# A change to a kernel

A Trainium2 kernel in raw Bass. Each change is traced through the code before it is run; then its result is given, and at the end why.

## The inputs

From the reference program:

~~~python
D_MODEL = 1024
BATCH = 1
SEQ = 256
DEPTH = 2
DEC_BATCH = 8
DEC_SEQ = 1
PAST_LEN = 2048
PAGE_SIZE = 128
N_EVEN = (DEPTH + 1) // 2
N_ODD = DEPTH // 2
ALPHA = (2 * DEPTH) ** 0.25
BETA = (8 * DEPTH) ** -0.25
LN_EPS = 1e-5
MIX_WIDTH = D_MODEL
A_HEADS = 4
A_DK = 128
A_DV = 128
A_WIDTH = A_HEADS * A_DV
A_CHUNK = 64
B_WIDTH = MIX_WIDTH - A_WIDTH
POOL_SIZES = (2, 4, 8, 16)
B_GROUPS = len(POOL_SIZES)
B_GW = B_WIDTH // B_GROUPS
POOL_CTX = max(POOL_SIZES) - 1
IN_A_WIDTH = 2 * A_HEADS * A_DK + 2 * A_WIDTH + B_WIDTH
C_HEADS = 16
C_KV_HEADS = 2
C_GROUP = C_HEADS // C_KV_HEADS
C_HD = 64
WINDOW = 128
C_SCALE = C_HD ** -0.5
IN_C_WIDTH = (C_HEADS + 2 * C_KV_HEADS) * C_HD
N_MEM = 256
M_HEADS = 4
M_HD = D_MODEL // M_HEADS
M_SCALE = M_HD ** -0.5
PEER_HEADS = 8
N_KEYS = 128
N_EXPERTS = N_KEYS * N_KEYS
PEER_DQ = 256
PEER_TOPK = 16
PEER_BLOCK = 128
kernel_name = 'hybrid_hgrn2_pool_swa_peer_step'
F32 = jnp.float32
~~~

The reference program's inputs, by name, type and shape:

~~~text
x_prompt: float32 [1, 256, 1024]
x_sample: float32 [8, 1, 1024]
mem_prompt: float32 [1, 256, 1024]
state_hgrn: float32 [1, 8, 4, 128, 128]
state_pool: float32 [1, 8, 15, 512]
cache_swa_k: float32 [1, 8, 128, 2, 64]
cache_swa_v: float32 [1, 8, 128, 2, 64]
cache_mem_k: float32 [2, 8, 256, 4, 256]
cache_mem_v: float32 [2, 8, 256, 4, 256]
w_in_a: float32 [1, 1024, 2560]
hgrn_gamma: float32 [2, 512]
hgrn_norm_g: float32 [1, 512]
pool_w: float32 [1, 4, 128, 128]
pool_scale: float32 [1, 512]
w_out_a: float32 [1, 1024, 1024]
w_in_c: float32 [1, 1024, 1280]
attn_sinks: float32 [1, 16]
w_out_c: float32 [1, 1024, 1024]
mem_wq: float32 [2, 1024, 1024]
mem_wkv: float32 [2, 1024, 2048]
mem_wo: float32 [2, 1024, 1024]
peer_wq: float32 [2, 1024, 2048]
peer_subkeys: float32 [2, 8, 2, 128, 128]
peer_u: float32 [2, 16384, 1024]
peer_v: float32 [2, 16384, 1024]
ln_g: float32 [2, 3, 1024]
ln_b: float32 [2, 3, 1024]
~~~

## The kernel

This version passes the check below. Parts that the changes do not touch are left out, as marked.

~~~python
from contextlib import ExitStack
import concourse.bass as bass
from concourse import mybir
F32 = mybir.dt.float32
F32R = mybir.dt.float32r
F16 = mybir.dt.float16
U32 = mybir.dt.uint32
ALU = mybir.AluOpType
ACT = mybir.ActivationFunctionType
AX = mybir.AxisListType.X
P = 128
D = 1024
DC = D // P
TP = 256
TS = 8
T = TP + TS
# ... lines 17 to 22 left out
CHUNK = 64
# ... lines 24 to 26 left out
KV = 2
HEADS_C = 16
HD = 64
MH = 4
MHD = 256
NMEM = 256
PH = 8
TOPK = 16
NKEYS = 128
LOWEST = -3.0e38
SLOTS = 4
HC = DC // 2
KEYS_LATER = 3
C_ID, C_ONE, C_MEAN, C_HEAD, C_IOTA = (n * P for n in range(5))
# ... lines 41 to 46 left out
        step = Step(nc, io, top)
        for layer in range(LAYERS):
# ... lines 49 to 61 left out
class Step:
    def __init__(self, nc, io, top):
        self.nc, self.io = nc, io
        self.sb = lambda name, shape, dt=F32, ctx=top: ctx.enter_context(nc.sbuf_tensor(name, shape, dt))
# ... lines 66 to 69 left out
        self.own, operand_hi = self.pair("sample_own_rows", [P, DC * T], "operand_hi", [P, DC, T])
        self.mixed, operand_lo = self.pair("mixed_T", [P, DC, T], "operand_lo", [P, DC, T])
        self.operand = (operand_hi, operand_lo)
        self.later = None
        self.squares, self.slab_hi = self.pair("squares", [P, DC, T], "slab_hi", [P, 2, DC, P])
        self.ps = top.enter_context(nc.psum_tensor("banks", [P, 8, 512], F32))
# ... lines 76 to 89 left out
        self.count = {"vector": 0, "scalar": 0, "gpsimd": 0}
# ... lines 91 to 95 left out
        for layer in range(LAYERS):
# ... lines 97 to 113 left out
    ident = property(lambda s: s.const[:, C_ID:C_ID + P])
# ... lines 115 to 121 left out
    def sem(self, name):
        s = self.nc.alloc_semaphore(name)
        self.layer_sems.append(s)
        return s
# ... lines 126 to 129 left out
    def link(self, engine, name, instruction, wait=True):
        sem = {"vector": self.vector_done, "scalar": self.scalar_done, "gpsimd": self.gpsimd_done}[name]
        self.count[name] += 1
        instruction.then_inc(sem, 1)
        if wait:
            engine.wait_ge(sem, self.count[name])
    def store(self, engine, dst, src):
        self.stores += 1
        engine.dma_start(dst, src).then_inc(self.stored, 16)
# ... lines 139 to 146 left out
    def load_until(self, sp, end):
        for n in range(self.loaded, min(end, len(self.slabs))):
            _, _, src, k = self.slabs[n]
            self.slot_free(sp, n)
            sp.dma_start(self.ring[:, n % SLOTS, :], src[k]).then_inc(self.slab_ready[n % SLOTS], 16)
        self.loaded = max(self.loaded, min(end, len(self.slabs)))
# ... lines 153 to 161 left out
        self.mem_k = self.sb(f"mem_k_T{layer}", [P, DC, NMEM], ctx=ctx)
        self.mem_v = self.sb(f"mem_v{layer}", [P, NMEM // P, D], ctx=ctx)
# ... lines 164 to 168 left out
        self.cache_ready = [self.sem(f"cache_{w}_ready{layer}") for w in "kv"]
# ... lines 170 to 172 left out
    def store_result(self):
        nc, io = self.nc, self.io
        with nc.Block("result", no_gpsimd_drain=True) as block:
            @block.sync
            def _(sp):
                sp.wait_ge(self.stored, 16 * self.stores)
# ... lines 179 to 181 left out
def split_high(step, act, n):
    nc, k = step.nc, step.split_number[n]
    step.wait_slab(act, n)
    for g in range(2):
# ... lines 186 to 190 left out
        cs = slice(g * HC, (g + 1) * HC)
        nc.scalar.activation(step.slab_hi[:, (k + 1) % 2, cs], step.slab(n)[:, cs], ACT.Copy).then_inc(step.slab_hi_ready, 1)
def split_low(step, engine, n, halves):
    nc, k = step.nc, step.split_number[n]
    for g in halves:
        cs = slice(g * HC, (g + 1) * HC)
        engine.wait_ge(step.slab_hi_ready, 2 * k + g + 1)
        (nc.gpsimd if engine is nc.gpsimd else nc.vector).tensor_tensor(
            step.ring_lo[:, n % SLOTS, cs], step.slab(n)[:, cs], step.slab_hi[:, (k + 1) % 2, cs].bitcast(F32),
            ALU.subtract).then_inc(step.slab_lo_ready[g], 1)
# ... lines 201 to 207 stand in the diff
    out = step.ps[:, bank, 0:width]
# ... lines 209 to 216 stand in the diff
        if c == HC - 1:
            last.then_inc(step.half_product_done, 1)
        if between is not None and c == between[0]:
            between[1]()
    last.then_inc(step.product_done, 1)
# ... lines 222 to 229 stand in the diff
        self.tag = tag = f"{'mixer' if which == 0 else 'cross'}_{layer}"
        self.sub = layer * 3 + which
        part = lambda n, k: room[:, n * T:(n + k) * T]
# ... lines 233 to 235 left out
        self.columns = room[:, (DC + 4) * T:(DC + 4) * T + 2 * count].rearrange("p (k w) -> p k w", w=2)
        self.mixed_hi = step.sem(f"mixed_chunk_hi_ready_{tag}")
        self.mixed_lo = step.sem(f"mixed_chunk_split_{tag}")
# ... lines 239 to 250 left out
        self.read = step.sem(f"query_chunk_read_{tag}")
        self.corrected = step.sem(f"query_chunk_corrected_{tag}")
    bank = staticmethod(lambda k: (k + 3) % QUERY_BANKS)
# ... lines 254 to 257 left out
    def tensor(self, pe):
        step, nc = self.step, self.step.nc
# ... lines 260 to 263 left out
            nc.tensor.matmul(mean, step.mean_d, self.total, start=True, stop=False)
            pe.wait_ge(self.res, DC)
            nc.tensor.matmul(mean, step.mean_d, step.x[:, DC - 1, :], start=False, stop=True).then_inc(self.mean, 1)
# ... lines 267 to 273 stand in the diff
                pe.wait_ge(self.read, k - QUERY_BANKS + 1)
            product(step, pe, self.query + k, self.bank(k), self.scaled_lo if k == 0 else None, later, TX,
                    (3, mean_product) if k == 0 else None)
# ... lines 277 to 280 left out
                last.then_inc(self.var, 1)
    def scalar(self, act, result, scale, after):
        step, nc = self.step, self.step.nc
# ... lines 284 to 290 stand in the diff
        if not self.split:
            split_high(step, act, self.base + 1)
# ... lines 293 to 314 left out
        nc.scalar.activation(step.rstd[:], step.ps[:, VAR_BANK, 0:T], ACT.Sqrt, bias=step.eps).then_inc(self.std, 1)
# ... lines 316 to 326 left out
        columns(self.count - 2)
        columns(self.count - 1)
        while done < self.count:
# ... lines 330 to 332 left out
    def corrected_before(n):
        return 2 if n < 6 else min(2 * (n - 4), n - 2)
# ... lines 335 to 347 stand in the diff
            split_low(step, dve, self.base + 1, (1,))
        scaled = lambda j: (dve.wait_ge(self.scaled_hi, j + 1),
                            nc.vector.scalar_tensor_tensor(out=step.later[:, 1, j, 0:T], in0=step.x[:, j, :], scalar=self.g(j),
                                                           in1=step.later[:, 0, j, 0:T].bitcast(F32), op0=ALU.mult,
                                                           op1=ALU.subtract).then_inc(self.scaled_lo, 1))
        for j in range(DC):
# ... lines 354 to 358 left out
            nc.vector.scalar_tensor_tensor(out=step.x[:, j, :], in0=step.x[:, j, :], scalar=ALPHA,
                                           in1=step.ps[:, j % 3, 0:T], op0=ALU.mult, op1=ALU.add).then_inc(self.res, 1)
# ... lines 361 to 364 left out
        for j in range(DC):
            nc.vector.tensor_tensor(step.x[:, j, :], step.x[:, j, :], mean, ALU.subtract).then_inc(self.centred, 1)
# ... lines 367 to 369 left out
        nc.vector.reciprocal(step.rstd[:], step.rstd[:]).then_inc(self.rstd_ready, 1)
# ... lines 371 to 395 left out
    def gpsimd(self, pool):
        step, nc = self.step, self.step.nc
        x = step.x
        for j in range(DC + self.count):
            if j >= self.split:
                split_low(step, pool, self.base + j, (0,))
            c = j - 2
            if 1 <= c < DC - 1:
# ... lines 404 to 406 left out
                nc.gpsimd.tensor_tensor(self.total, self.total if c >= 2 else x[:, 0, :], x[:, c, :],
                                        ALU.add).then_inc(self.added, 1)
        slabs_split(step, pool, self.query + self.count - 1)
# ... lines 410 to 416 stand in the diff
    with nc.Block(f"out_mixer_{layer}", no_gpsimd_drain=True) as block:
        @block.sync
        def _(sp):
            sp.wait_ge(step.stored, 16 * step.stores)
            for j in range(2 * DC):
                step.load_until(sp, fold.base + j + 1 + SLOTS)
                if j >= KEYS_LATER and j - KEYS_LATER < TS:
                    step.load_cache(sp, layer, 0, j - KEYS_LATER)
        @block.tensor
        def _(pe):
            fold.tensor(pe)
        @block.scalar
        def _(act):
            fold.scalar(act, result, scale, nothing)
        @block.vector
        def _(dve):
            fold.vector(dve, result, scale, nothing)
        @block.gpsimd
        def _(pool):
            fold.gpsimd(pool)
    step.used += 2 * DC
def out_and_peer_query(step, layer, big, qT, keys, keys_ready):
    nc, io = step.nc, step.io
    NQ = 2 * PH
    L = f"_{layer}"
    flat = big[:].rearrange("p n t -> p (n t)")
    fold = Fold(step, layer, 1, NQ, flat)
    step.rstd = flat[:, 16 * T:17 * T]
    xh, xl = step.operand
    result = lambda k: qT[:, k, :]
    with nc.Block(f"out_cross_{layer}", no_gpsimd_drain=True) as block:
# ... lines 448 to 451 left out
        def _(sp):
            for j in range(DC + NQ):
                step.load_until(sp, fold.base + j + 1 + SLOTS)
                if j == DC:
                    sp.dma_start(keys, io["subkeys"][layer]).then_inc(keys_ready, 16)
        @block.tensor
        def _(pe):
            fold.tensor(pe)
        @block.scalar
        def _(act):
            def normed(n):
                j = n - 1
                if 0 <= j < DC:
                    act.wait_ge(s_x, j + 1)
                    nc.scalar.activation(step.x[:, j, :], step.x[:, j, :], ACT.Identity, scale=fold.g(j),
                                         bias=fold.b(j)).then_inc(s_n, 1)
                    act.wait_ge(s_n, j + 1)
                    nc.scalar.activation(xh[:, j, :], step.x[:, j, :], ACT.Copy).then_inc(s_xh, 1)
            fold.scalar(act, result, 1.0, normed)
        @block.vector
        def _(dve):
            def scaled_and_low(n):
                if n < DC:
                    nc.vector.tensor_tensor(step.x[:, n, :], step.x[:, n, :], step.rstd[:], ALU.mult).then_inc(s_x, 1)
                j = n - 2
                if 0 <= j < DC:
                    dve.wait_ge(s_xh, j + 1)
                    nc.vector.tensor_tensor(xl[:, j, :], step.x[:, j, :], xh[:, j, :].bitcast(F32), ALU.subtract)
            fold.vector(dve, result, 1.0, scaled_and_low)
        @block.gpsimd
        def _(pool):
            fold.gpsimd(pool)
    step.used += DC + NQ
class MemoryProducts:
    def __init__(self, step, layer, base, mem, bank):
        self.step, self.base, self.mem, self.bank_of = step, base, mem, bank
        self.values_T = None
        self.read = step.sem(f"memory_chunk_copied{layer}")
        self.copied = step.sem(f"memory_value_chunk_copied{layer}")
        self.turned = step.sem(f"memory_value_chunk_transposed{layer}")
    def bank(self, k):
        return self.step.ps[:, self.bank_of + k % 2, :]
    def product(self, pe, k):
        if k >= 2:
            pe.wait_ge(self.read, k - 1)
        product(self.step, pe, self.base + k, self.bank_of + k % 2, None, self.mem, NMEM)
    def transpose(self, pe, k):
        if k < DC:
            return
        nc = self.step.nc
        pe.wait_ge(self.copied, k - DC + 1)
        for m in range(NMEM // P):
            last = nc.tensor.transpose(self.bank(k)[:, NMEM + m * P:NMEM + (m + 1) * P],
                                       self.values_T[:, k % 2, m * P:(m + 1) * P], self.step.ident)
        last.then_inc(self.turned, 1)
    def copy(self, act, k):
        step, nc = self.step, self.step.nc
# ... lines 509 to 516 left out
        step, nc = self.step, self.step.nc
# ... lines 518 to 521 left out
def hgrn_pool_mixer(step, layer):
    nc, io, ps = step.nc, step.io, step.ps
    H4 = HEADS_A
    NP, NS = H4 * TP, H4 * TS
    base = step.used
    with ExitStack() as ctx:
        def sb(name, shape, c=ctx, dt=F32):
            return step.sb(name, shape, dt, ctx=c)
# ... lines 530 to 550 left out
        rows = sb("sample_value_key_rows", [NS, 2, P])
# ... lines 552 to 554 left out
        NB = 3
# ... lines 556 to 598 left out
        memory = MemoryProducts(step, layer, base + 20, (mem_hi, mem_lo), 4)
        memory.values_T = values_T
# ... lines 601 to 620 left out
            def _(sp):
                for g, cs in enumerate(x_halves):
                    sp.dma_start(step.x[:, cs], io["x"][:, cs]).then_inc(x_ready[g], 16)
                step.load_until(sp, base + 2)
                for dst, name in ((gam, "gamma"), (ng, "norm_g"), (psc, "pool_scale")):
                    sp.dma_start(dst[:], io[name]).then_inc(params, 16)
                step.load_until(sp, base + SLOTS)
                sp.dma_start(step.const[:], io["const"]).then_inc(step.constants_ready, 16)
                sp.dma_start(step.ln[:], io["ln"]).then_inc(step.constants_ready, 16)
                step.load_until(sp, base + 21 + SLOTS)
                sp.wait_ge(step.constants_ready, 32)
# ... lines 632 to 797 left out
        base = step.used
        with ExitStack() as c1, nc.Block("mixer_attention", no_gpsimd_drain=True) as block:
# ... lines 800 to 1031 left out
            def _(pool):
# ... lines 1033 to 1053 left out
                for g in range(H4):
# ... lines 1055 to 1057 left out
                    dst, without = wins[g % 2], g % 2
# ... lines 1059 to 1073 left out
            def _(dve):
# ... lines 1075 to 1148 left out
                for b in range(2):
                    dve.wait_ge(s_sd, b + 1)
                    link(nc.vector.reciprocal(sq[:, half_of(b)], sq[:, half_of(b)]))
                    link(nc.vector.tensor_tensor(out_h[:, half_of(b)], ps[:, 2 + b, :], sq[:, half_of(b)], ALU.mult))
                    for h in (2 * b, 2 * b + 1):
                        gated(h, slice(0, TP), h * TP, (h + 1) * TP)
                dve.wait_ge(s_sd, 3)
                link(nc.vector.reciprocal(sq_s[:], sq_s[:]))
                link(nc.vector.tensor_tensor(by_fours(out_h[:, NP:NP + NS]), sample_T, by_fours(sq_s[:]), ALU.mult))
# ... lines 1158 to 1163 stand in the diff
    with ExitStack() as ctx:
        def sb(name, shape, c=ctx, dt=F32):
            return step.sb(name, shape, dt, ctx=c)
        kT = sb("window_k_T", [P, KV, T])
        vt = sb("window_v", [P, 2, KV, P])
        vs = sb("window_v_sample", [TS, KV, P])
        kx = sb("sample_k_T", [P, TS, KV, P])
        vx = sb("sample_v", [P, TS, KV, P])
        snk = sb("sinks", [P, HEADS_C + 1])
        nsnk = sb("negative_sinks", [P, HEADS_C + 1])
# ... lines 1174 to 1177 left out
        windows_ready = step.sem("sample_windows_ready")
        PAIRS = TS * KV
        own_q = sb("sample_own_queries1", [P, PAIRS, 32])
        own_p = sb("sample_own_probabilities", [P, PAIRS, 32])
        s_own = step.sem("sample_own_operands_ready")
        s_k = step.sem("sample_key_column_ready")
        s_vrow = step.sem("sample_value_row_stored")
        with nc.Block("window_in", no_gpsimd_drain=True) as block:
# ... lines 1186 to 1189 left out
            def _(sp):
                step.load_until(sp, base + 12 + SLOTS)
            @block.gpsimd
            def _(pool):
                for dst, name in ((snk[:], "sinks"), (mem[:], "mem")):
                    pool.dma_start(dst, io[name]).then_inc(late, 16)
                for j in range(1, 14):
                    split_low(step, pool, base + j, (0,))
                slabs_split(step, pool, base + 13)
            @block.vector
            def _(dve):
                for j in range(1, 14):
                    split_low(step, dve, base + j, (1,))
                    if j >= 10:
                        cs = slice(2 * (j - 10), 2 * (j - 9))
                        dve.wait_ge(s_mh, j - 9)
                        nc.vector.tensor_tensor(mem_lo[:, cs], mem[:, cs], mem_hi[:, cs].bitcast(F32), ALU.subtract)
            @block.tensor
            def _(pe):
                for j in range(1, 12):
                    if j >= 4:
                        pe.wait_ge(s_cp, j - 3)
                    product(step, pe, base + j, j % 4)
            @block.scalar
            def _(act):
                split_high(step, act, base + 1)
                for j in range(12):
                    split_high(step, act, base + j + 2)
                    if j >= 8:
                        cs = slice(2 * (j - 8), 2 * (j - 7))
                        act.wait_ge(late, 32)
                        nc.scalar.activation(mem_hi[:, cs], mem[:, cs], ACT.Copy).then_inc(s_mh, 1)
                    act.wait_ge(step.product_done, step.product_count(base + j))
                    if j < 8:
                        bank = ps[:, j % 4 if j else TokenNorm.FIRST_BANK, 0:T]
                        ins = nc.scalar.activation(step.q[:, j, :], bank, ACT.Copy, scale=HD ** -0.5)
                    elif j < 10:
                        ins = nc.scalar.activation(kT[:, j - 8, :], ps[:, j % 4, 0:T], ACT.Copy)
                    else:
                        ins = nc.scalar.activation(v_T[:, j - 10, :], ps[:, j % 4, 0:T], ACT.Copy)
                    ins.then_inc(s_cp, 1)
        step.used += 12
        base = step.used
        with ExitStack() as c1, nc.Block("window_prompt", no_gpsimd_drain=True) as block:
            NB = 3
# ... lines 1235 to 1237 left out
            den = sb("denominators", [P, NB, 2], c1)
            esk = sb("sink_terms", [P, NB, 2], c1)
            s_s = step.sem("window_scores_ready")
            s_mk = step.sem("window_scores_masked")
            s_m = step.sem("window_maxima_ready")
            s_e = step.sem("window_exp_ready")
            s_p = step.sem("window_probabilities_ready")
            s_t = step.sem("window_transposed")
            s_pt = step.sem("window_transposed_copied")
            s_o = step.sem("window_output_ready")
# ... lines 1248 to 1253 stand in the diff
            @block.gpsimd
            def _(pool):
                for dst, name in ((kx[:, :, :, 0:P - 1], "window_k"), (vx[0:P - 1], "window_v")):
                    pool.dma_start(dst, io[name]).then_inc(windows_ready, 16)
                step.link(pool, "gpsimd", nc.gpsimd.memset(own_q[:], 0.0))
                nc.gpsimd.memset(own_p[:], 0.0).then_inc(s_own, 1)
                pool.wait_ge(s_own, 1)
                for e in range(2):
                    rows = slice(e * HD, (e + 1) * HD)
                    for kv in range(KV):
                        own = bass.AP(own_q, 40 * kv + 4 * e, [own_q[:].ap[0], [128, TS // 2], [80, 2], [1, 4]])
                        nc.gpsimd.tensor_copy(own[rows], step.q[rows, 4 * kv:4 * kv + 4, TP:T].rearrange(
                            "p j (a b) -> p a b j", b=2)).then_inc(s_own, 1)
                        pool.wait_ge(s_own, 2 + 2 * e + kv)
                nc.gpsimd.tensor_copy(kx[:, :, :, P - 1], kT[:, :, TP:T].rearrange("p k b -> p b k")).then_inc(s_k, 1)
                pool.wait_ge(s_k, 1)
# ... lines 1270 to 1272 left out
            @block.sync
            def _(sp):
                sp.wait_ge(s_vc, 2 * KV)
# ... lines 1276 to 1282 stand in the diff
                    e, j, kv = h % 2, h // 2, h // (HEADS_C // KV)
                    rows = slice(e * HD, (e + 1) * HD)
                    if h >= 2:
                        pe.wait_ge(s_mk, h - 1)
                    nc.tensor.matmul(ps[:, h % 2, 0:P], step.q[rows, j, 0:P], kT[rows, kv, 0:P], start=True, stop=True)
                    nc.tensor.matmul(ps[:, h % 2, P:3 * P], step.q[rows, j, P:TP], kT[rows, kv, 0:TP], start=True,
                                     stop=True).then_inc(s_s, 1)
                def transposes(h):
                    pe.wait_ge(s_p, h + 1)
                    if h >= 2:
                        pe.wait_ge(s_pt, h - 1)
                    for k in range(3):
                        last = nc.tensor.transpose(ps[:, 2 + h % 2, k * P:(k + 1) * P], sc[:, h % NB, k * P:(k + 1) * P],
                                                   step.ident)
                    last.then_inc(s_t, 1)
                def values(h):
                    kv = h // (HEADS_C // KV)
                    pe.wait_ge(s_vc, 2 * KV)
                    pe.wait_ge(s_pt, h + 1)
                    if h >= 2:
                        pe.wait_ge(s_oc, h - 1)
                    bank = ps[:, 4 + h % 2, :]
                    nc.tensor.matmul(bank[:, 0:P], vt[:, 0, kv, :], pt[:, h % 2, 0:P], start=True, stop=True)
# ... lines 1306 to 1311 stand in the diff
                for kv in range(KV):
                    for t, (a, b) in enumerate(((0, P), (P, TP), (TP, T))):
# ... lines 1314 to 1325 stand in the diff
                values(HEADS_C - 1)
            @block.vector
            def _(dve):
                link = lambda ins, wait=True: step.link(dve, "vector", ins, wait)
                dve.wait_ge(late, 32)
                link(nc.vector.tensor_scalar(nsnk[:], snk[:], -1.0, None, ALU.mult))
                def head_scores(h):
                    b = h % NB
                    dve.wait_ge(s_s, h + 1)
                    if h >= NB:
                        dve.wait_ge(s_t, h - NB + 1)
                    nc.vector.tensor_tensor(sc[:, b, :], ps[:, h % 2, 0:3 * P], step.masks, ALU.add).then_inc(s_mk, 1)
# ... lines 1338 to 1341 left out
                    nc.vector.tensor_scalar(neg[:, b, :], neg[:, b, :], nsnk[:, h:h + 1], None, ALU.min).then_inc(s_m, 1)
                def head_rest(h):
                    b = h % NB
                    dve.wait_ge(s_e, h + 1)
                    link(nc.vector.tensor_tensor(den[:, b, :], den[:, b, :], esk[:, b, :], ALU.add))
                    link(nc.vector.reciprocal(den[:, b, :], den[:, b, :]))
                    for t, (lo, hi) in enumerate(QK):
                        last = nc.vector.tensor_scalar(sc[:, b, lo:hi], sc[:, b, lo:hi], den[:, b, t:t + 1], None, ALU.mult)
                    last.then_inc(s_p, 1)
                def head_out(h):
                    e = h % 2
# ... lines 1353 to 1366 stand in the diff
            def _(act):
                def head_exp(h):
                    b = h % NB
                    act.wait_ge(s_m, h + 1)
                    if h >= NB:
                        act.wait_ge(s_p, h - NB + 1)
                    for t, (lo, hi) in enumerate(QK):
                        nc.scalar.activation(sc[:, b, lo:hi], sc[:, b, lo:hi], ACT.Exp, bias=neg[:, b, t:t + 1],
                                             accum_out=den[:, b, t:t + 1])
                    nc.scalar.activation(esk[:, b, :], neg[:, b, :], ACT.Exp, bias=snk[:, h:h + 1]).then_inc(s_e, 1)
                def head_copy(h):
                    act.wait_ge(s_t, h + 1)
# ... lines 1379 to 1384 stand in the diff
                        for kv in range(KV):
                            act.wait_ge(s_vT, kv + 1)
                            nc.scalar.activation(vt[:, :, kv, :], ps[:, 4 + kv, 0:TP].rearrange("p (a b) -> p a b", a=2),
                                                 ACT.Copy).then_inc(s_vc, 1)
# ... lines 1389 to 1471 stand in the diff
    L = f"_{layer}"
    ck, cv = step.cache
    NR = P // MH
    with ExitStack() as ctx:
        own = step.own[:, 0:TS * MH * 2 * NR]
        own_row = bass.AP(step.own, 0, [step.own[:].ap[0], [MH * 2 * NR + 1, TS], [2 * NR, MH], [NR, 2]])
        with ExitStack() as c1, nc.Block("cross_attention" + L, no_gpsimd_drain=True) as block:
            room = step.squares[:].rearrange("p c t -> p (c t)")
            pr = room[:, 0:4 * NMEM].rearrange("p (a b m) -> p a b m", a=2, b=2)
            pt = room[:, 4 * NMEM:4 * NMEM + 4 * TP].rearrange("p (a b t) -> p a b t", a=2, b=2)
            sm = step.sb("cross_small" + L, [P, 2, 2, 2], ctx=c1)
            ss = step.sb("cross_sample_p" + L, [P, NMEM], ctx=c1)
# ... lines 1484 to 1486 left out
            s_s = step.sem("cross_scores_ready" + L)
            s_m = step.sem("cross_maxima_ready" + L)
            s_e = step.sem("cross_exp_ready" + L)
            s_p = step.sem("cross_probabilities_ready" + L)
            s_t = step.sem("cross_transposed" + L)
            s_pt = step.sem("cross_transposed_copied" + L)
            s_o = step.sem("cross_output_ready" + L)
            s_oc = step.sem("cross_output_copied" + L)
# ... lines 1495 to 1498 left out
            def _(sp):
                for b in range(TS):
                    step.load_cache(sp, layer, 1, b)
            @block.gpsimd
            def _(pool):
                nc.gpsimd.memset(own, 0.0).then_inc(s_zero, 1)
                for j in range(DC):
                    nc.gpsimd.tensor_tensor(step.x[:, j, :], step.x[:, j, :], step.rstd[:], ALU.mult).then_inc(s_xn, 1)
                for j in range(DC):
                    pool.wait_ge(s_xn, j + 1)
                    nc.gpsimd.tensor_scalar(step.x[:, j, :], step.x[:, j, :], step.ln[:, layer * 3, 0, j:j + 1],
                                            step.ln[:, layer * 3, 1, j:j + 1], ALU.mult, ALU.add)
                pool.wait_ge(s_zero, 1)
            s_sm = step.sem("cross_sample_maxima_ready" + L)
            s_se = step.sem("cross_sample_exp_ready" + L)
            s_sp = step.sem("cross_sample_probabilities_ready" + L)
            s_st = step.sem("cross_sample_probabilities_transposed" + L)
            s_sy = step.sem("cross_sample_probabilities_copied" + L)
            s_so = step.sem("cross_sample_output_copied" + L)
            s_sot = step.sem("cross_sample_output_transposed" + L)
            @block.tensor
            def _(pe):
# ... lines 1521 to 1549 left out
                def left(b, h, c):
                    col = ((b * MH + h) * 2 + c) * NR
                    return own[:, col:col + NR]
                def sample_scores(b):
# ... lines 1554 to 1678 left out
    nc, io, ps = step.nc, step.io, step.ps
# ... lines 1680 to 1682 left out
        rows = step.sb("decoded_expert_rows" + L, [P, 2, TOPK // 2], U32, ctx=ctx)
# ... lines 1684 to 1697 left out
GROUP = 4
PIECES = 2
# ... lines 1700 to 1707 left out
def peer_up(step, layer, big, qT, scratch, keys_ready, row_index, row_gate, ahead):
    nc, io, ps = step.nc, step.io, step.ps
    L = f"_{layer}"
    base = step.used
    ub = step.slabs[base][1]
    keys = scratch[:, 0:2 * PH * P].rearrange("p (k n) -> p k n", n=P)
    xh, xl = step.operand
# ... lines 1715 to 1723 left out
    NB = 3
    GBANKS = 5
    iota = ps[:, 7, 0:P]
    with ExitStack() as c1, nc.Block("peer_up" + L, no_gpsimd_drain=True) as block:
# ... lines 1728 to 1733 left out
        rows = step.sb("one_hot_gates" + L, [P, NB, PIECES, GROUP, P], F16, ctx=c1)
# ... lines 1735 to 1746 left out
        s_e = step.sem("gate_exp_ready" + L)
# ... lines 1748 to 1765 left out
        def _(sp):
            with sp.Fori(1, NKEYS // SLOTS) as i:
                for s in range(SLOTS):
                    sp.wait_ge(step.u_product, half_done(SLOTS * i + s - SLOTS, 1))
                    sp.dma_start(step.ring[:, s, :], io["u"][layer * P + SLOTS * i + s]).then_inc(step.slab_ready[s], 16)
            step.loaded = base + NKEYS
            step.load_until(sp, base + NKEYS + SLOTS)
# ... lines 1773 to 1775 left out
        def _(pool):
            def split(i, s):
                for g in range(2):
                    pool.wait_ge(s_hi, 2 * (SLOTS * i + s) + g + 1)
                    buf = (2 * s + g) % 4
                    nc.gpsimd.tensor_tensor(step.ring_lo[:, s, g * HC:(g + 1) * HC, :],
                                            step.slab(s)[:, g * HC:(g + 1) * HC, :], hi[:, buf].bitcast(F32),
                                            ALU.subtract).then_inc(step.u_split, 1)
            with pool.Fori(0, NKEYS // SLOTS) as i:
                for s in range(SLOTS):
                    split(i, s)
            pool.wait_ge(step.u_split, 2 * (ub + NKEYS))
# ... lines 1788 to 1932 left out
        def _(dve):
# ... lines 1934 to 1944 left out
            def route(t, heads, score, chosen):
                NQ, H = 2 * heads, slice(0, heads)
# ... lines 1947 to 2083 left out
def peer_down(step, layer, big, row_index, row_gate, ahead):
    nc, io, ps = step.nc, step.io, step.ps
    L = f"_{layer}"
    base = step.used
    vb = step.slabs[base][1]
    HALF = D // 2
    NG = TOPK // 2
    NB = 4
    room = step.squares[:].rearrange("p c t -> p (c t)")
    dense = room[:, 0:NKEYS * TS]
    own = room[:, 1536:1536 + NG * 32].rearrange("p (j n) -> p j n", n=32)
# ... lines 2095 to 2123 left out
        s_own = step.sem("own_columns_ready" + L)
        s_val = step.sem("decoded_values_added" + L)
        s_part = step.sem("decoded_parts_copied" + L)
        s_ys = step.sem("decoded_output_ready" + L)
        s_xt = step.sem("x_tokens_transposed" + L)
        s_xc = step.sem("x_tokens_copied" + L)
# ... lines 2130 to 2136 left out
        def _(sp):
            sp.wait_ge(s_y, 2)
            sp.wait_ge(s_dense, 1)
            sp.dma_start(step.hidden, dense).then_inc(s_out, 16)
            with sp.Fori(1, NKEYS // SLOTS) as i:
                for s in range(SLOTS):
                    sp.wait_ge(step.v_split, 2 * (vb + SLOTS * i + s + 1 - SLOTS))
                    sp.dma_start(step.ring[:, s, :], io["v"][layer * P + SLOTS * i + s]).then_inc(step.slab_ready[s], 16)
            step.loaded = base + NKEYS
            step.load_until(sp, base + NKEYS + SLOTS)
            norm.sync(sp)
# ... lines 2148 to 2327 left out
        self.step, self.layer, self.z, self.small, self.next_slab = step, layer, z, small, next_slab
# ... lines 2329 to 2356 left out
        step = self.step
# ... lines 2358 to 2363 left out
        step, nc, z = self.step, self.step.nc, self.z
        xh, xl = step.operand
        link = lambda ins: step.link(dve, "vector", ins)
# ... lines 2367 to 2409 left out
        step, nc, z = self.step, self.step.nc, self.z
# ... lines 2411 to 2435 left out
        xh, xl = step.operand
# ... lines 2437 to 2450 left out
        step, nc, z = self.step, self.step.nc, self.z
        xh, xl = step.operand
# ... lines 2453 to 2477 left out
        step, nc = self.step, self.step.nc
        xh, xl = step.operand
# ... lines 2480 to 2518 left out
def kernel(**inputs):
# ... lines 2520 to 2546 left out
    for layer in range(LAYERS):
# ... lines 2548 to 2565 left out
    io = {k: nc.dram_tensor(f"in_{k}", v.shape, F32, kind="ExternalInput").ap() for k, v in arrays.items()}
    for k, shape in _OUTS.items():
        io[k] = nc.dram_tensor(f"out_{k}", shape, F32, kind="ExternalOutput").ap()
# ... lines 2569 to 2586 left out
~~~

## The check

Each version is built for the chip and then run in the instruction-level simulator with its race detector on. The run must end, and the outputs must be finite and agree with the reference within bounds. A version can fail by a data race, a semaphore race, a deadlock, NaN or inf, wrong values, a read of memory that it has not written, or a refusal by the build. The simulator fills memory that was never written with NaN and refuses most reads of bytes that still belong to an earlier tile. The race detector takes semaphore waits and drains, with what follows from them, as order. Queue order serves between TensorE's matmuls and transposes, except in the row-tile case below; on another engine it does not order a compute instruction's write after an earlier compute instruction's read, whatever the distance. It also counts as data races, when nothing orders them, two engines on one PSUM bank and 32-partition quadrant, reads included; two matmuls from different row tiles of one tiling mode into one bank and quadrant; and two Pool instructions in which different Q7 cores both read or both write the same 16 partitions, the cores being counted from each operand's start partition. A wait on an engine's compute instruction covers its earlier compute instructions. Most reads of SBUF or PSUM bytes last written under another tensor's name are refused, padding included.

## Change 1, to the kernel above

~~~diff
--- before.py
+++ after.py
@@ -201,7 +201,7 @@
 def slabs_split(step, pool, n, halves=(0,)):
     for g in halves:
         pool.wait_ge(step.slab_lo_ready[g], step.split_number[n] + 1)
-def product(step, pe, n, bank, s_part=None, operand=None, width=T, between=None):
+def product(step, pe, n, bank, s_part=None, operand=None, width=T, between=None, s_from=0):
     nc, k = step.nc, step.split_number[n]
     xh, xl = operand or step.operand
     wh, wl = step.slab_hi[:, (k + 1) % 2], step.ring_lo[:, n % SLOTS]
@@ -209,8 +209,8 @@
     for c in range(DC):
         if c % HC == 0:
             pe.wait_ge(step.slab_lo_ready[c // HC], k + 1)
-        if s_part is not None:
-            pe.wait_ge(s_part, c + 1)
+        if s_part is not None and c >= s_from:
+            pe.wait_ge(s_part, c + 1 - s_from)
         nc.tensor.matmul(out, wh[:, c, :], xh[:, c, :], start=(c == 0), stop=False)
         nc.tensor.matmul(out, wh[:, c, :], xl[:, c, :], start=False, stop=False)
         last = nc.tensor.matmul(out, wl[:, c, :], xh[:, c, :], start=False, stop=(c == DC - 1))
@@ -222,8 +222,8 @@
 QUERY_BANKS = 6
 MEAN_BANK, VAR_BANK = 6, 7
 class Fold:
-    def __init__(self, step, layer, which, count, room, split=0):
-        self.step, self.layer, self.which, self.count, self.split = step, layer, which, count, split
+    def __init__(self, step, layer, which, count, room, split=0, chunks=0):
+        self.step, self.layer, self.which, self.count, self.split, self.chunks = step, layer, which, count, split, chunks
         self.base = step.used
         self.query = self.base + DC
         number_slabs(step, self.base, DC + count)
@@ -267,7 +267,7 @@
         for j in range(DC):
             if j >= 3:
                 pe.wait_ge(self.res, j - 2)
-            product(step, pe, self.base + j, j % 3, self.mixed_lo if j == 0 else None)
+            product(step, pe, self.base + j, j % 3, self.mixed_lo if j == 0 else None, s_from=self.chunks)
         for k in range(self.count):
             if k >= QUERY_BANKS:
                 pe.wait_ge(self.cols, k - QUERY_BANKS + 1)
@@ -284,7 +284,7 @@
         hi = step.operand[0]
         if not self.split:
             split_high(step, act, self.base)
-        for c in range(DC):
+        for c in range(self.chunks, DC):
             nc.scalar.activation(hi[:, c, :], step.mixed[:, c, :], ACT.Copy).then_inc(self.mixed_hi, 1)
         nc.scalar.activation(step.later[:, 0, :, T:TX], step.ln[:, self.sub].rearrange("p w c -> p c w"),
                              ACT.Copy).then_inc(self.mixed_hi, 1)
@@ -335,13 +335,13 @@
     def vector(self, dve, result, scale, after):
         step, nc = self.step, self.step.nc
         hi, lo = step.operand
-        for c in range(DC):
-            dve.wait_ge(self.mixed_hi, c + 1)
+        for c in range(self.chunks, DC):
+            dve.wait_ge(self.mixed_hi, c + 1 - self.chunks)
             nc.vector.tensor_tensor(lo[:, c, :], step.mixed[:, c, :], hi[:, c, :].bitcast(F32),
                                     ALU.subtract).then_inc(self.mixed_lo, 1)
-            if c == HC - 1 and not self.split:
+            if c == self.chunks + HC - 1 and not self.split:
                 split_low(step, dve, self.base, (1,))
-        dve.wait_ge(self.mixed_hi, DC + 1)
+        dve.wait_ge(self.mixed_hi, DC + 1 - self.chunks)
         nc.vector.tensor_tensor(step.later[:, 1, :, T:TX], step.ln[:, self.sub].rearrange("p w c -> p c w"),
                                 step.later[:, 0, :, T:TX].bitcast(F32), ALU.subtract)
         if not self.split:
@@ -410,7 +410,7 @@
 def out_and_cross_query(step, layer):
     nc = step.nc
     room = step.cache[1][:].rearrange("p b m d -> p (b m d)")
-    fold = Fold(step, layer, 0, DC, room, 2)
+    fold = Fold(step, layer, 0, DC, room, 2, CHUNKS_AHEAD if layer % 2 else 0)
     result = lambda k: step.q[:, k, :]
     scale = MHD ** -0.5
     nothing = lambda n: None
@@ -1158,6 +1158,8 @@
                 for h in range(H4):
                     gated(h, slice(TP, T), NP + h * TS, NP + (h + 1) * TS)
         step.used += 16
+SAMPLE_AT = (4, 6, 8, 10)
+CHUNKS_AHEAD = 6
 def window_mixer(step, layer):
     nc, io, ps = step.nc, step.io, step.ps
     base = step.used
@@ -1248,6 +1250,22 @@
             s_oc = step.sem("window_output_copied")
             s_vT = step.sem("window_values_transposed")
             s_vc = step.sem("window_values_copied")
+            ss = sb("sample_scores", [P, P], c1)
+            rows_o = sb("sample_output_rows", [P, P], c1)
+            sm = sb("sample_small", [P, 3], c1)
+            s_ss = step.sem("sample_scores_ready")
+            s_sm = step.sem("sample_maxima_ready")
+            s_se = step.sem("sample_exp_ready")
+            s_sp = step.sem("sample_probabilities_ready")
+            s_spt = step.sem("sample_probabilities_T_ready")
+            s_spc = step.sem("sample_probabilities_T_copied")
+            s_so = step.sem("sample_output_ready")
+            s_sor = step.sem("sample_output_rows_copied")
+            s_soT = step.sem("sample_output_transposed")
+            s_sx = step.sem("sample_output_in_mixed")
+            s_xc = step.sem("window_mixed_chunk_hi_ready")
+            between = ps[:, 5, 0:P]
+            xh, xl = step.operand
             memory = MemoryProducts(step, layer, base, (mem_hi, mem_lo), 6)
             memory.values_T = sb("memory_values_T1", [P, 2, NMEM], c1)
             QK = ((0, P), (P, 3 * P))
@@ -1276,7 +1294,19 @@
                 sp.dma_start(vx[P - 1:P], vs[:]).then_inc(s_vrow, 16)
                 step.store(sp, io["window_k_prompt"], kT[0:HD, :, P:TP])
                 step.store(sp, io["window_v_prompt"], vt[:, 1, :, 0:HD])
-                step.load_until(sp, base + 16 + SLOTS)
+                for k in range(2 * DC):
+                    step.load_until(sp, base + k + 1 + SLOTS)
+                    if k < DC:
+                        sp.wait_ge(memory.read, k + 1)
+                        step.store(sp, io["mem_k_out"][layer, :, k, :], step.mem_k[:, k, :])
+                    if k == DC:
+                        sp.wait_ge(windows_ready, 32)
+                        sp.wait_ge(s_k, 1)
+                        step.store(sp, io["window_k_sample"], kx[0:HD])
+                        sp.wait_ge(s_vrow, 16)
+                        step.store(sp, io["window_v_sample"], vx[:, :, :, 0:HD])
+                sp.wait_ge(memory.read, 2 * DC)
+                step.store(sp, io["mem_v_out"][layer], step.mem_v[:])
             @block.tensor
             def _(pe):
                 def scores(h):
@@ -1306,6 +1336,31 @@
                     nc.tensor.matmul(bank[:, P:TP], vt[:, 0, kv, :], pt[:, h % 2, P:2 * P], start=True, stop=False)
                     nc.tensor.matmul(bank[:, P:TP], vt[:, 1, kv, :], pt[:, h % 2, 2 * P:3 * P], start=False,
                                      stop=True).then_inc(s_o, 1)
+                def each_pair(left, right, bank):
+                    for w in range(4):
+                        for q in range(4):
+                            b, kv = 2 * q + w // 2, w % 2
+                            last = nc.tensor.matmul(bank[32 * q:32 * q + 32, :], left[:, b * KV + kv, :], right[:, b, kv, :],
+                                                    start=(w == 0), stop=(w == 3))
+                    return last
+                def sample(h):
+                    if h in SAMPLE_AT:
+                        pe.wait_ge(s_oc, h - 2)
+                    if h == SAMPLE_AT[0]:
+                        pe.wait_ge(windows_ready, 32)
+                        pe.wait_ge(s_k, 1)
+                        pe.wait_ge(s_own, 5)
+                        each_pair(own_q, kx, between).then_inc(s_ss, 1)
+                    elif h == SAMPLE_AT[1]:
+                        pe.wait_ge(s_sp, 1)
+                        nc.tensor.transpose(between, ss[:], step.ident).then_inc(s_spt, 1)
+                    elif h == SAMPLE_AT[2]:
+                        pe.wait_ge(s_spc, 1)
+                        pe.wait_ge(s_vrow, 16)
+                        each_pair(own_p, vx, between).then_inc(s_so, 1)
+                    elif h == SAMPLE_AT[3]:
+                        pe.wait_ge(s_sor, 1)
+                        nc.tensor.transpose(between, rows_o[:], step.ident).then_inc(s_soT, 1)
                 pe.wait_ge(late, 32)
                 scores(0)
                 scores(1)
@@ -1314,12 +1369,15 @@
                         last = nc.tensor.transpose(ps[0:b - a, 4 + kv, t * P:(t + 1) * P], v_T[:, kv, a:b], step.ident)
                     last.then_inc(s_vT, 1)
                 for h in range(HEADS_C):
+                    sample(h)
                     memory.product(pe, h)
                     if h:
                         memory.transpose(pe, h - 1)
                     if h + 2 < HEADS_C:
                         scores(h + 2)
                     transposes(h)
+                    if h in SAMPLE_AT:
+                        pe.wait_ge((s_se, s_spc, s_sor, s_sx)[SAMPLE_AT.index(h)], 1)
                     if h:
                         values(h - 1)
                 memory.transpose(pe, 2 * DC - 1)
@@ -1353,14 +1411,39 @@
                     rows = slice(e * HD, (e + 1) * HD)
                     dve.wait_ge(s_o, h + 1)
                     nc.vector.tensor_copy(step.mixed[rows, h // 2, 0:TP], ps[rows, 4 + h % 2, 0:TP]).then_inc(s_oc, 1)
+                def sample(h):
+                    if h == SAMPLE_AT[0]:
+                        dve.wait_ge(s_ss, 1)
+                        link(nc.vector.tensor_reduce(sm[:, 0:1], between, AX, ALU.max, negate=True))
+                        nc.vector.tensor_scalar(sm[:, 0:1], sm[:, 0:1], nsnk[:, HEADS_C:], None, ALU.min).then_inc(s_sm, 1)
+                    elif h == SAMPLE_AT[1] - 1:
+                        dve.wait_ge(s_se, 1)
+                        link(nc.vector.tensor_tensor(sm[:, 1:2], sm[:, 1:2], sm[:, 2:3], ALU.add))
+                        link(nc.vector.reciprocal(sm[:, 1:2], sm[:, 1:2]))
+                        nc.vector.tensor_scalar(ss[:], ss[:], sm[:, 1:2], None, ALU.mult).then_inc(s_sp, 1)
+                    elif h == SAMPLE_AT[3]:
+                        dve.wait_ge(s_soT, 1)
+                        o = between.rearrange("p (b k e j) -> p k e j b", b=TS, k=KV, e=2)
+                        dst = step.mixed[:].rearrange("p (k j) t -> p k j t", k=KV)
+                        for e in range(2):
+                            rows = slice(e * HD, (e + 1) * HD)
+                            last = nc.vector.tensor_copy(dst[rows, :, :, TP:T], o[rows, :, e])
+                        last.then_inc(s_sx, 1)
+                def chunk_low(c):
+                    dve.wait_ge(s_xc, c + 1)
+                    nc.vector.tensor_tensor(xl[:, c, :], step.mixed[:, c, :], xh[:, c, :].bitcast(F32), ALU.subtract)
                 head_scores(0)
                 for h in range(HEADS_C):
                     if h + 1 < HEADS_C:
                         head_scores(h + 1)
+                    sample(h)
                     head_rest(h)
                     if h >= 2:
                         head_out(h - 2)
                     split_low(step, dve, base + h + 2, (1,))
+                    if h == HEADS_C - 1:
+                        for c in range(CHUNKS_AHEAD):
+                            chunk_low(c)
                 for h in range(HEADS_C - 2, HEADS_C):
                     head_out(h)
             @block.scalar
@@ -1379,6 +1462,23 @@
                     if h >= 2:
                         act.wait_ge(s_o, h - 1)
                     nc.scalar.activation(pt[:, h % 2, :], ps[:, 2 + h % 2, 0:3 * P], ACT.Copy).then_inc(s_pt, 1)
+                def sample(h):
+                    if h == SAMPLE_AT[0]:
+                        act.wait_ge(s_sm, 1)
+                        nc.scalar.activation(ss[:], between, ACT.Exp, bias=sm[:, 0:1], accum_out=sm[:, 1:2])
+                        nc.scalar.activation(sm[:, 2:3], sm[:, 0:1], ACT.Exp, bias=snk[:, HEADS_C:]).then_inc(s_se, 1)
+                    elif h == SAMPLE_AT[1]:
+                        act.wait_ge(s_spt, 1)
+                        act.wait_ge(s_own, 1)
+                        own = bass.AP(own_p, 0, [own_p[:].ap[0], [128, TS // 2], [40, 4], [1, 8]])
+                        nc.scalar.activation(own, between.rearrange("p (a w r) -> p a w r", w=4, r=8), ACT.Copy).then_inc(s_spc, 1)
+                    elif h == SAMPLE_AT[2]:
+                        act.wait_ge(s_so, 1)
+                        nc.scalar.activation(rows_o[:], between, ACT.Copy).then_inc(s_sor, 1)
+                def chunk_high(c):
+                    act.wait_ge(s_sx, 1)
+                    act.wait_ge(s_oc, 2 * c + 2)
+                    nc.scalar.activation(xh[:, c, :], step.mixed[:, c, :], ACT.Copy).then_inc(s_xc, 1)
                 for h in range(HEADS_C):
                     head_exp(h)
                     if h == 0:
@@ -1389,83 +1489,20 @@
                             nc.scalar.activation(vs[:, kv, :], ps[0:TS, 4 + kv, TP:TP + P], ACT.Copy).then_inc(s_vc, 1)
                     if h:
                         head_copy(h - 1)
+                    sample(h)
                     split_high(step, act, base + h + 2)
                     memory.copy(act, h)
                     if h:
                         memory.copy_transposed(act, h - 1)
+                    if h == HEADS_C - 2:
+                        for c in range(CHUNKS_AHEAD // 2):
+                            chunk_high(c)
+                    elif h == HEADS_C - 1:
+                        for c in range(CHUNKS_AHEAD // 2, CHUNKS_AHEAD):
+                            chunk_high(c)
                 memory.copy_transposed(act, 2 * DC - 1)
                 head_copy(HEADS_C - 1)
         step.used += 16
-        with ExitStack() as c1, nc.Block("window_sample", no_gpsimd_drain=True) as block:
-            ss = sb("sample_scores", [P, P], c1)
-            rows_o = sb("sample_output_rows", [P, P], c1)
-            sm = sb("sample_small", [P, 3], c1)
-            s_s = step.sem("sample_scores_ready")
-            s_m = step.sem("sample_maxima_ready")
-            s_e = step.sem("sample_exp_ready")
-            s_p = step.sem("sample_probabilities_ready")
-            s_pt = step.sem("sample_probabilities_T_ready")
-            s_pc = step.sem("sample_probabilities_T_copied")
-            s_o = step.sem("sample_output_ready")
-            s_or = step.sem("sample_output_rows_copied")
-            s_oT = step.sem("sample_output_transposed")
-            @block.sync
-            def _(sp):
-                for k in range(DC):
-                    step.store(sp, io["mem_k_out"][layer, :, k, :], step.mem_k[:, k, :])
-                step.store(sp, io["mem_v_out"][layer], step.mem_v[:])
-                sp.wait_ge(windows_ready, 32)
-                sp.wait_ge(s_k, 1)
-                step.store(sp, io["window_k_sample"], kx[0:HD])
-                sp.wait_ge(s_vrow, 16)
-                step.store(sp, io["window_v_sample"], vx[:, :, :, 0:HD])
-            @block.tensor
-            def _(pe):
-                def each_pair(left, right, bank):
-                    for w in range(4):
-                        for q in range(4):
-                            b, kv = 2 * q + w // 2, w % 2
-                            last = nc.tensor.matmul(ps[32 * q:32 * q + 32, bank, 0:P], left[:, b * KV + kv, :], right[:, b, kv, :],
-                                                    start=(w == 0), stop=(w == 3))
-                    return last
-                pe.wait_ge(windows_ready, 32)
-                pe.wait_ge(s_k, 1)
-                pe.wait_ge(s_own, 5)
-                each_pair(own_q, kx, 0).then_inc(s_s, 1)
-                pe.wait_ge(s_p, 1)
-                nc.tensor.transpose(ps[:, 2, 0:P], ss[:], step.ident).then_inc(s_pt, 1)
-                pe.wait_ge(s_pc, 1)
-                pe.wait_ge(s_vrow, 16)
-                each_pair(own_p, vx, 3).then_inc(s_o, 1)
-                pe.wait_ge(s_or, 1)
-                nc.tensor.transpose(ps[:, 4, 0:P], rows_o[:], step.ident).then_inc(s_oT, 1)
-            @block.scalar
-            def _(act):
-                act.wait_ge(s_m, 1)
-                nc.scalar.activation(ss[:], ps[:, 0, 0:P], ACT.Exp, bias=sm[:, 0:1], accum_out=sm[:, 1:2])
-                nc.scalar.activation(sm[:, 2:3], sm[:, 0:1], ACT.Exp, bias=snk[:, HEADS_C:]).then_inc(s_e, 1)
-                act.wait_ge(s_pt, 1)
-                act.wait_ge(s_own, 1)
-                own = bass.AP(own_p, 0, [own_p[:].ap[0], [128, TS // 2], [40, 4], [1, 8]])
-                nc.scalar.activation(own, ps[:, 2, 0:P].rearrange("p (a w r) -> p a w r", w=4, r=8), ACT.Copy).then_inc(s_pc, 1)
-                act.wait_ge(s_o, 1)
-                nc.scalar.activation(rows_o[:], ps[:, 3, 0:P], ACT.Copy).then_inc(s_or, 1)
-            @block.vector
-            def _(dve):
-                link = lambda ins, wait=True: step.link(dve, "vector", ins, wait)
-                dve.wait_ge(s_s, 1)
-                link(nc.vector.tensor_reduce(sm[:, 0:1], ps[:, 0, 0:P], AX, ALU.max, negate=True))
-                nc.vector.tensor_scalar(sm[:, 0:1], sm[:, 0:1], nsnk[:, HEADS_C:], None, ALU.min).then_inc(s_m, 1)
-                dve.wait_ge(s_e, 1)
-                link(nc.vector.tensor_tensor(sm[:, 1:2], sm[:, 1:2], sm[:, 2:3], ALU.add))
-                link(nc.vector.reciprocal(sm[:, 1:2], sm[:, 1:2]))
-                nc.vector.tensor_scalar(ss[:], ss[:], sm[:, 1:2], None, ALU.mult).then_inc(s_p, 1)
-                dve.wait_ge(s_oT, 1)
-                o = ps[:, 4, 0:P].rearrange("p (b k e j) -> p k e j b", b=TS, k=KV, e=2)
-                dst = step.mixed[:].rearrange("p (k j) t -> p k j t", k=KV)
-                for e in range(2):
-                    rows = slice(e * HD, (e + 1) * HD)
-                    nc.vector.tensor_copy(dst[rows, :, :, TP:T], o[rows, :, e])
 def cross_attention(step, layer):
     nc, io, ps = step.nc, step.io, step.ps
     base = step.used
~~~

### Trace

1. Hunks, in order.
- `product` gains `s_from`; its `s_part` waits start at that chunk.
- `Fold` gains `chunks`. `tensor`, `scalar` and `vector` begin the split of `mixed` there, and the `mixed_hi` and `mixed_lo` counts are shifted.
- `out_and_cross_query` passes 6 on odd layers. `SAMPLE_AT` and `CHUNKS_AHEAD` are new.
- `window_prompt` gains `ss`, `rows_o`, `sm`, eleven semaphores, `between` (bank 5, columns 0:128), and `xh`, `xl`.
- Sync gets interleaved loads and stores of `mem_k`, `mem_v`, `kx` and `vx`.
- PE, DVE and ACT get `sample`; ACT and DVE get `chunk_high` and `chunk_low`.
- The block `window_sample` goes.

2. Bank 5 on entry. `values(h)` uses bank `4 + h % 2`, so odd heads use bank 5. PE at the start of trip 4 has issued values 0 to 2, of which values(1) is in bank 5. `pe.wait_ge(s_oc, h - 2)` is `s_oc >= 2`, met by `head_out(1)`, which has read bank 5. The initial value transposes in bank 5 were read by ACT before `s_vc`, which `values` awaits. At trips 6, 8 and 10 the waits are 4, 6 and 8, covering heads 3, 5 and 7, the last odd heads issued. Entry is closed each time.

3. Bank 5 on exit. Trip h ends with `values(h - 1)`, an odd head, into bank 5. Before it stands a wait on `(s_se, s_spc, s_sor, s_sx)[index]`.
- Trip 4: DVE reads `between`, then `s_sm`, then ACT reads it, and `s_se` on ACT's second instruction covers both.
- Trips 6 and 8: ACT is the only reader, ending in `s_spc` and `s_sor`.
- Trip 10: two DVE copies, `s_sx` on the last.
All readers finish before values 3, 5, 7 and 9. Other traffic meanwhile is in banks 0-3, 4 and 6-7. The PSUM page of the Trainium skill makes any two engines on one bank and quadrant an error, reads included; here semaphores separate them.

4. Do these waits form a cycle? Trip 4: PE needs `s_oc` 2, from DVE trip 3. DVE `sample(4)` follows `head_scores(5)`, whose `s_s >= 6` came in PE trip 3, and needs only `s_ss`. ACT `sample(4)` follows `head_exp(4)` (`s_m` 5, DVE trip 3) and `head_copy(3)` (`s_t` 4, PE trip 3). PE `transposes(4)` needs `s_p` 5 from `head_rest(4)`, after DVE's sample, which needs `s_e` 5, issued by ACT before its sample. The chain runs forward.
DVE takes `s_se` in trip 5; its `head_scores(6)` needs `scores(6)`, issued before PE's `s_se` wait. Trip 6 needs `s_sp` from DVE trip 5. Trip 8 needs `s_spc` and `s_vrow`, both earlier. Trip 10 needs `s_oc` 8, from `head_out(7)` in DVE trip 9, fed by values(7) of PE trip 8. DVE trip 10 first runs `head_scores(11)`, with `s_s` 12 and `s_t` 9 from PE trips 9 and 8. No cycle.

5. Operands of the sample work. `own_q` is complete at `s_own >= 5` (one memset, four copies). `kx` is complete at `windows_ready` 32 and `s_k`. `own_p` is zeroed at `s_own >= 1` before ACT writes it, and `vx` needs `s_vrow` plus the earlier `windows_ready`. `each_pair` writes 32 partitions per q, with `start` at w = 0, one group per quadrant; the PSUM page clears bits by bank and quadrant, so the four groups do not disturb each other. DVE's uses of `sm` are separated by `link`; ACT's `sm` and `ss` come before `s_se`. Each operand of DVE and ACT is SBUF or PSUM, legal, with fp32 written.

6. Sync. On entry slabs up to base+3 are requested. Trip k loads base+k+4, then for k < 8 waits `memory.read >= k + 1`. ACT trip k splits base+k+2 before `memory.copy(act, k)`; that slab was requested by trip k-2. PE product(k) needs an older slab. So `read` advances, and the final load end is base+20, as before. `kx` and `vx` stores keep all their waits.

7. `mem_v` is written by `copy_transposed`; does `memory.read >= 16` cover it? The increments are in left-out lines. PE's `product(k)` waits `read >= k - 1` and then writes the bank into which `transpose(k - 2)` put the value transposes; only an increment after `copy_transposed(k - 2)` would keep that bank free of ACT's read. So one increment per chunk, late for value chunks, is what the printed waits fit; 16 then means all of `mem_v`. Not visible directly, but consistent.

8. `chunk_high(c)` waits `s_sx` and `s_oc >= 2c + 2`: heads 2c and 2c+1 plus the sample columns are all written. For c = 5 that is 12, `head_out(11)` in DVE trip 13; ACT asks in trip 15. `operand_hi` was last read by PE in `window_in`, where ACT waited for every product, so overwriting it is ordered. The memory products use `(mem_hi, mem_lo)` instead.

9. `pair` is left out, but `mixed_T` and `operand_lo` look like two names for the same bytes. Is `xl[:, c]` over `mixed[:, c]` then harmful? ACT's read precedes `s_xc`, which DVE awaits; DVE's own earlier writes are ordered through `s_oc`, `s_sx` and `s_xc`. Heads 12 to 15 write only chunks 6 and 7, and the sample columns were written in trip 10, so nobody writes or reads chunks 0-5 as `mixed` afterwards. In `Fold`, chunks 6 and 7 alone are read under that name.

10. Cycle at the tail? DVE trip 15 waits `s_xc` 6. ACT trip 15 before that needs product(15) and transpose(14) of PE trip 15; those need `read` 14, `copied` 7 and slab base+15, all from earlier trips. `head_rest(15)` precedes `chunk_low`, so PE's `transposes(15)` is not held. `head_out(14)` and `head_out(15)` follow freely.

11. Fold counts with 6: ACT gives `mixed_hi` 1, 2 and then 3 for the `ln` copy; DVE waits 1, 2, then DC + 1 - 6 = 3. PE waits `mixed_lo` 1 and 2 at c = 6 and 7. Chunks 0-5 carry no increment; they rest on the block end, as do `mem_lo` in `window_in` and the old last copies into `mixed`. The odd test `c == self.chunks + HC - 1` gives 9, never met, but it needs `not self.split`, and split is 2 here. The cross fold keeps 0. A further wait on `mixed_hi` in left-out `Fold` lines cannot be ruled out.

12. Space: 1036 bytes per partition move into a block holding `sc`, `pt` and `values_T`; the total cannot be formed. Two semaphores more.

13. Forecast: no fault found. The riskiest new access is `each_pair` into bank 5 among the odd heads, closed by `pe.wait_ge(s_oc, h - 2)` on entry and the `SAMPLE_AT.index(h)` wait on exit. What is left is hidden counts and space. A pass is expected.

Verdict before the run: it passes the check (chance of passing: 83 in 100).

### Result

The version passed the check. It also gave the right result on a Trainium2 chip.

## Why change 1 passed

A near version failed with a data race:

~~~text
PsumBankConflict: PSUM bank conflict (core 0): DVE READ(banks) and the earlier PE WRITE(banks) both use PSUM bank 0, partitions 0-31, and nothing orders them: the earlier instruction is PE instruction #7907 and engine DVE is only synchronized with PE instructions through #7896.
Prior Instruction I-13287 :  PE Matmult out=[dt.float32@banks_set+384:[[4096, 32], [1, 128]]] in=[dt.float32@sample_k_T_set+128:[[2048, 128], [1, 128]], dt.float32@sample_own_queries1_set+32:[[512, 128], [1, 32]]] start_tensor_calc=False stop_tensor_calc=False tile_size=(128, 32) tile_position=(0, 0) 
[cut]
~~~

From that version to this one (the hunks that bear on the fault; 6 others are left out):

~~~diff
--- before.py
+++ after.py
@@ -1265,6 +1265,5 @@
             s_sx = step.sem("sample_output_in_mixed")
             s_xc = step.sem("window_mixed_chunk_hi_ready")
-            scores_s, probs_T = ps[:, 0, 3 * P:4 * P], ps[:, 2, 3 * P:4 * P]
-            out_s, out_T = ps[:, 4, 3 * P:4 * P], ps[:, 5, 3 * P:4 * P]
+            between = ps[:, 5, 0:P]
             xh, xl = step.operand
             memory = MemoryProducts(step, layer, base, (mem_hi, mem_lo), 6)
@@ -1346,19 +1345,21 @@
                     return last
                 def sample(h):
+                    if h in SAMPLE_AT:
+                        pe.wait_ge(s_oc, h - 2)
                     if h == SAMPLE_AT[0]:
                         pe.wait_ge(windows_ready, 32)
                         pe.wait_ge(s_k, 1)
                         pe.wait_ge(s_own, 5)
-                        each_pair(own_q, kx, scores_s).then_inc(s_ss, 1)
+                        each_pair(own_q, kx, between).then_inc(s_ss, 1)
                     elif h == SAMPLE_AT[1]:
                         pe.wait_ge(s_sp, 1)
-                        nc.tensor.transpose(probs_T, ss[:], step.ident).then_inc(s_spt, 1)
+                        nc.tensor.transpose(between, ss[:], step.ident).then_inc(s_spt, 1)
                     elif h == SAMPLE_AT[2]:
                         pe.wait_ge(s_spc, 1)
                         pe.wait_ge(s_vrow, 16)
-                        each_pair(own_p, vx, out_s).then_inc(s_so, 1)
+                        each_pair(own_p, vx, between).then_inc(s_so, 1)
                     elif h == SAMPLE_AT[3]:
                         pe.wait_ge(s_sor, 1)
-                        nc.tensor.transpose(out_T, rows_o[:], step.ident).then_inc(s_soT, 1)
+                        nc.tensor.transpose(between, rows_o[:], step.ident).then_inc(s_soT, 1)
                 pe.wait_ge(late, 32)
                 scores(0)
@@ -1369,4 +1370,5 @@
                     last.then_inc(s_vT, 1)
                 for h in range(HEADS_C):
+                    sample(h)
                     memory.product(pe, h)
                     if h:
@@ -1375,7 +1377,8 @@
                         scores(h + 2)
                     transposes(h)
+                    if h in SAMPLE_AT:
+                        pe.wait_ge((s_se, s_spc, s_sor, s_sx)[SAMPLE_AT.index(h)], 1)
                     if h:
                         values(h - 1)
-                    sample(h)
                 memory.transpose(pe, 2 * DC - 1)
                 values(HEADS_C - 1)
~~~

The change could most easily have broken at the PSUM bank that the sample work shares with the head loop. Here the work has `between = ps[:, 5, 0:P]`. `pe.wait_ge(s_oc, h - 2)` holds PE until DVE has copied out the last odd head, and after `transposes(h)` the wait on `(s_se, s_spc, s_sor, s_sx)` holds back `values(h - 1)`, the next write to bank 5, until ACT or DVE has read.

The near version put `scores_s` in bank 0, columns 384 to 511, and issued `each_pair` at the end of trip 4. The message names a PE write at `banks_set+384` with `own_q` offset 32 (w = 1, q = 0, the fifth matmul) and a DVE read of bank 0. The reader is likely `head_scores(6)`, whose `s_s` count covers PE only through `scores(6)`. Three transposes, three matmuls of `values(3)` and five of `each_pair` follow that, 11 in all, which fits #7896 to #7907 if waits carry no number.

Disjoint columns do not help. The deciding rule, in the check and the PSUM page of the Trainium skill, counts two engines on one bank and 32-partition quadrant, reads included; message and page agree.

The trace in hindsight. The forecast was right. Steps 2 and 3 decided it: entry to and exit from bank 5 are both held by waits, and step 4 shows that these waits form no cycle. The recounts agree: `s_oc` 2, 4, 6, 8; `mixed_hi` 1, 2, 3; 512 + 512 + 12 = 1036 bytes; eleven new semaphores against nine. Step 7 inferred the `memory.read` increments from left-out lines, step 9 guessed what `pair` does, and steps 11 and 12 left hidden `Fold` waits and the space total open. The pass settles that none of these breaks the check, but it does not show that the guesses about `memory.read` and `pair` are the actual mechanism.

To carry over. When work is moved into a loop that already cycles PSUM banks, check for each borrowed bank and quadrant a wait before its first write on the loop's last reader, and one before the loop's next write on the borrower's last reader. Free columns in a bank that another engine is reading do not separate them.
